# A change to a kernel

A Trainium2 kernel in raw Bass. Each change is traced through the code before it is run; then its result is given, and at the end why.

## The inputs

From the reference program:

~~~python
D_MODEL = 1024
BATCH = 1
SEQ = 256
DEPTH = 2
N_MEM = 256
EPS = 1e-6
Q_BLOCK = 128
FFN_DIM = 2816
A_HEADS = 4
A_Q_LORA = 384
A_KV_LORA = 256
A_NOPE = 128
A_ROPE = 64
A_V = 128
ROPE_BASE = 10000.0
B_HEADS = 4
B_HEAD_DIM = 128
B_WIDTH = B_HEADS * B_HEAD_DIM
B_CONV = 4
B_CHUNK = 128
C_HEADS = 8
C_Q_LORA = 384
C_KV_LORA = 256
C_NOPE = 128
C_V = 128
IDX_HEADS = 8
IDX_DIM = 64
TOPK_MAX = 256
X_HEADS = 4
X_HEAD_DIM = 128
AB_IN = A_Q_LORA + A_KV_LORA + A_ROPE + 3 * B_WIDTH
AB_SPLITS = (A_Q_LORA, A_Q_LORA + A_KV_LORA, A_Q_LORA + A_KV_LORA + A_ROPE,
             A_Q_LORA + A_KV_LORA + A_ROPE + B_WIDTH, A_Q_LORA + A_KV_LORA + A_ROPE + 2 * B_WIDTH)
AB_MIX = A_HEADS * A_V + B_WIDTH
C_IN = C_Q_LORA + C_KV_LORA + IDX_HEADS * IDX_DIM + IDX_DIM + IDX_HEADS
C_SPLITS = (C_Q_LORA, C_Q_LORA + C_KV_LORA, C_Q_LORA + C_KV_LORA + IDX_HEADS * IDX_DIM,
            C_Q_LORA + C_KV_LORA + IDX_HEADS * IDX_DIM + IDX_DIM)
N_EVEN = (DEPTH + 1) // 2
~~~

The reference program's inputs, by name, type and shape:

~~~text
x: float32 [1, 256, 1024]
mem: float32 [1, 256, 1024]
positions: int32 [1, 256]
norm_g: float32 [2, 8, 1024]
mem_norm_g: float32 [2, 1024]
ffn_w_gate: float32 [2, 2, 1024, 2816]
ffn_w_up: float32 [2, 2, 1024, 2816]
ffn_w_down: float32 [2, 2, 2816, 1024]
xa_wq: float32 [2, 1024, 512]
xa_wk: float32 [2, 1024, 512]
xa_wv: float32 [2, 1024, 512]
xa_wo: float32 [2, 512, 1024]
ab_w_in: float32 [1, 1024, 2240]
ab_w_out: float32 [1, 1024, 1024]
mla_cq_g: float32 [1, 384]
mla_ckv_g: float32 [1, 256]
mla_w_uq: float32 [1, 384, 768]
mla_w_ukv: float32 [1, 256, 1024]
ml_conv_w: float32 [1, 4, 512]
ml_conv_b: float32 [1, 512]
ml_wq: float32 [1, 4, 128, 128]
ml_wk: float32 [1, 4, 128, 128]
ml_w_gates: float32 [1, 1536, 8]
ml_b_gates: float32 [1, 8]
ml_gn_g: float32 [1, 512]
ml_skip: float32 [1, 512]
c_w_in: float32 [1, 1024, 1224]
c_w_out: float32 [1, 1024, 1024]
c_cq_g: float32 [1, 384]
c_ckv_g: float32 [1, 256]
c_w_uq: float32 [1, 384, 1024]
c_w_uk: float32 [1, 8, 256, 128]
c_w_uv: float32 [1, 8, 256, 128]
~~~

## The kernel

This version passes the check below. Parts that the changes do not touch are left out, as marked.

~~~python
import numpy as np
import concourse.bass as bass
from concourse import mybir
from contextlib import ExitStack
F32, F32R, I32 = mybir.dt.float32, mybir.dt.float32r, mybir.dt.int32
ALU, ACT, AX = mybir.AluOpType, mybir.ActivationFunctionType, mybir.AxisListType
P = 128
TOK, D, L = 256, 1024, 2
NT, KT = TOK // P, D // P
FF = 2816
PAIRS = FF // (2 * P)
EPS = 1e-6
HD = 128
ROPE, HALF = 64, 32
# ... lines 15 to 21 left out
CH = 2048
RING = 4
RAWS = 2
BANKS = 4
INS = ['x', 'mem', 'positions', 'norm_g', 'mem_norm_g', 'ffn_w_gate', 'ffn_w_up', 'ffn_w_down', 'xa_wq', 'xa_wk',
       'xa_wv', 'xa_wo', 'ab_w_in', 'ab_w_out', 'mla_cq_g', 'mla_ckv_g', 'mla_w_uq', 'mla_w_ukv', 'ml_conv_w',
       'ml_conv_b', 'ml_wq', 'ml_wk', 'ml_w_gates', 'ml_b_gates', 'ml_gn_g', 'ml_skip', 'c_w_in', 'c_w_out',
       'c_cq_g', 'c_ckv_g', 'c_w_uq', 'c_w_uk', 'c_w_uv']
def weight_chunks(A):
    out = []
    def cols(w, c0, c1):
        return w[:, c0:c1].rearrange("(k p) n -> p k n", p=P)
    def add(name, *parts, split=True, down=False):
        out.append((name, parts, split, down))
    def fill(s):
        if s in FILL:
            n, l, i = FILL[s][1], int(FILL[s][2]), int(FILL[s][4])
            add(FILL[s], cols(A[f'xa_w{n}'][l], 256 * i, 256 * (i + 1)))
    def ffn(s):
        fill(s)
        l, j = s // 4, (s % 4) // 2
        g, u, d = A['ffn_w_gate'][l, j], A['ffn_w_up'][l, j], A['ffn_w_down'][l, j]
        def up(p):
            add(f"G{s}.{p}", cols(g, 2 * P * p, 2 * P * (p + 1)))
            add(f"U{s}.{p}", cols(u, 2 * P * p, 2 * P * (p + 1)))
        up(0)
        for p in range(PAIRS):
# ... lines 49 to 57 stand in the diff
            i = int(name[4])
            add(name, cols(A[f'xa_w{name[1]}'][l], 256 * i, 256 * (i + 1)))
        rows(f"xo{l}", A['xa_wo'][l])
    ffn(0)
    fill(1)
    w = A['ab_w_in'][0]
    for name, c0, c1 in AB_COLS[:7]:
        add(name, cols(w, c0, c1))
    uq = [cols(A['mla_w_uq'][0], 384 * i, 384 * (i + 1)) for i in range(2)]
    add("ua", *uq, *(A[n][0].rearrange("h p n -> p h n") for n in ('ml_wq', 'ml_wk')), split=False)
# ... lines 68 to 74 stand in the diff
    fill(5)
    for name, *parts in C_COLS:
        add(name, *[cols(A['c_w_in'][0], c0, c1) for c0, c1 in parts])
    uq = [cols(A['c_w_uq'][0], 512 * i, 512 * (i + 1)) for i in range(2)]
    uk, uv = ([A[n][0, 4 * i:4 * (i + 1)].rearrange("h (k p) n -> p (h k) n", p=P) for i in range(2)]
              for n in ('c_w_uk', 'c_w_uv'))
    add("ca", *uq, uk[0], split=False)
    add("cb", uk[1], *uv, split=False)
    rows("co", A['c_w_out'][0])
# ... lines 84 to 86 left out
AB_COLS = [("ab.0", 0, 256), ("ab.1", 256, 512), ("ab.2", 448, 704), ("xm.0", 704, 960), ("xm.1", 960, 1216),
           ("vm.0", 1216, 1472), ("vm.1", 1472, 1728), ("og.0", 1728, 1984), ("og.1", 1984, 2240)]
C_COLS = [("c.0", (0, 256)), ("c.1", (256, 512)), ("c.2", (512, 640), (1096, 1224)), ("qi.0", (640, 896)),
          ("qi.1", (896, 1152))]
UNITS = [("mla", t, i) for t in range(NT) for i in range(2)]
UNITS += [("xa0", t, i) for t in range(NT) for i in range(2)]
UNITS += [("dsa", t, i) for t in range(NT) for i in range(4)]
UNITS += [("xa1", t, i) for t in range(NT) for i in range(2)]
# ... lines 95 to 101 stand in the diff
def units_of(key):
    return [u for u, unit in enumerate(UNITS) if unit[0] == key]
def bank_uses():
    out = []
# ... lines 106 to 108 left out
    def ffn(s):
        fill(s)
        out.extend(f"{w}{s}.{p}{j}" for p in range(PAIRS) for w in "GU" for j in "ab")
    def names(text):
        out.extend(text.split())
# ... lines 114 to 131 stand in the diff
    fill(5)
    names("c.0 c.1 c.2 qi.0 kiT qi.1")
    out.extend(SPARSE.format(*units_of("dsa")).split())
    cross(1, 6)
# ... lines 136 to 138 left out
SPARSE = """
    rel0.0 rel0.1 rel1.0 rel1.1 ccqT.0 ccqT.1 cckvT rel0.2 rel0.3 cuq.0.0 rel1.2 rel1.3 cuk.0 cuq.0.1
    score{0} cuk.1 cuv.0.0 score{1} cuq.1.0 pT{0} cuk.2 cuv.1.0 pv{0} score{2} pT{1} cuq.1.1 cuk.3 pv{1} cuv.0.1
    score{3} pT{2} cuv.1.1 pv{2} score{4} pT{3} pv{3} score{5} pT{4} score{6} pv{4} pT{5} score{7} pv{5} pT{6}
    pv{6} pT{7} pv{7}"""
# ... lines 144 to 153 left out
def build(nc, A, out):
    ctx = ExitStack()
    with ctx:
# ... lines 157 to 160 left out
        raw = sb("raw", [P, RAWS, CH])
        w_ring = sb("w_ring", [P, RING, 2, CH], F32R)
        w_hi, w_lo = w_ring[:, :, 0, :], w_ring[:, :, 1, :]
# ... lines 164 to 166 left out
        h_hi, h_lo = h_both[:, :, 0, :], h_both[:, :, 1, :]
        m_hi = sb("m_hi", [P, KT, TOK], F32R)
        m_lo = sb("m_lo", [P, KT, TOK], F32R)
# ... lines 170 to 181 left out
        xcT, ogT = shared[:, 0], shared[:, 1]
# ... lines 183 to 229 left out
        pT = work[:, 2048:3072].rearrange("p (a h k n) -> p a h k n", a=2, h=2, k=2)
# ... lines 231 to 250 left out
        scT = vmT.rearrange("p h n -> p (h n)").rearrange("p (t h n) -> p t h n", t=NT, h=4)
        sq = flat(V[:, 1, :, :]).rearrange("p (g n) -> p g n", g=8)
        state = flat(mkT)[:, 0:520].rearrange("p (h n) -> p h n", h=4)
# ... lines 254 to 257 left out
        score = vaug[:, :, :, :].rearrange("p a b c -> p (a b c)")[:, 0:512].rearrange("p (t n) -> p t n", t=NT)
        dmask = xmT[:, :, :].rearrange("p a b -> p (a b)")[:, 0:512].rearrange("p (t n) -> p t n", t=NT)
        chunks = weight_chunks(A)
        C = {c[0]: n for n, c in enumerate(chunks)}
        n_split, n_down, seen_s, seen_d = [], [], 0, 1
        for _, _, split, down in chunks:
# ... lines 264 to 277 left out
        split_hi = sem("split_hi")
        split_lo = sem("split_lo")
        down_done = sem("down_done")
# ... lines 281 to 319 left out
        og_done = sem("og_done")
# ... lines 321 to 329 left out
        freed, count = {}, [0] * BANKS
# ... lines 331 to 341 left out
        def size(c):
            parts = chunks[c][1]
            return parts[0].shape[1], sum(part.shape[2] for part in parts)
# ... lines 345 to 349 left out
        def raw_of(c):
            return (n_split[c] - 1) % RAWS
        def landed(c, i=0):
            name, _, split, _ = chunks[c]
            if not split:
                return resident_full[name], landings[c]
            return raw_full[raw_of(c)], landings[c] + 16 * (3 * TURN // RAWS) * i
        def used(c):
            name, _, _, down = chunks[c]
            if down:
                return down_done, n_down[c]
            return full(name + "b" if name[0] in "GU" else LAST_USE.get(name, name))
# ... lines 362 to 366 left out
        CW, CB, GN, SK, CQ, CKV, CCQ, CCKV, MG = 0, 16, 20, 24, 28, 31, 33, 36, 38
        NP = MG + L * KT
        def mem_gain(name, k):
            c = MG + int(name[2]) * KT + k
            return pcol[:, c:c + 1]
# ... lines 372 to 383 left out
        def _(sp):
            sp.dma_start(grow[:, :], A['norm_g'].rearrange("l j (k p) -> (l j k) p", p=P)).then_inc(gain_load, 16)
            for t in range(NT):
                sp.dma_start(x[:, t, :], A['x'][0, P * t:P * (t + 1), :]).then_inc(x_load[t], 16)
            def load_first(half):
                o = slice(4 * half, 4 * (half + 1))
                dst = raw[:, 0, :].rearrange("p (k n) -> p k n", k=KT)
                sp.dma_start(dst[:, o, :], chunks[0][1][0][:, o, :]).then_inc(raw_full[0] if half else first_load, 16)
# ... lines 392 to 414 left out
            def load_resident(c):
                sp.wait_ge(*used(c - RING))
                n0 = 0
                for part in chunks[c][1]:
                    k, n = part.shape[1], part.shape[2]
                    sp.dma_start(w_raw[:, c % RING, n0:n0 + k * n].rearrange("p (k n) -> p k n", k=k), part)\
                        .then_inc(resident_full[chunks[c][0]], 16)
                    n0 += k * n
            def load_ffn(s):
# ... lines 424 to 427 left out
                for c in range(max(c0, 1), c1):
                    load(c)
                    if c == 1:
                        sp.dma_start(stage, A['mem'][0].rearrange("(t p) n -> p t n", p=P)).then_inc(mem_load, 16)
# ... lines 432 to 465 left out
        def _(pool):
# ... lines 467 to 502 left out
            with nc.allow_non_contiguous_dma(reason="256 positions, 96 gate rows"):
                pool.dma_start(pos_i[:, :], A['positions'].rearrange("a (t p) -> p (a t)", p=P)).then_inc(pos_load, 16)
                pool.dma_start(w_gates[:, :, :], A['ml_w_gates'][0].rearrange("(k p) n -> p k n", p=P))\
                    .then_inc(gates_load, 16)
            pool.dma_start(b_gates[:, :], A['ml_b_gates'].to_broadcast([P, 8])).then_inc(gates_load, 16)
# ... lines 508 to 544 left out
        def _(pe):
# ... lines 546 to 556 left out
            def ready(name):
                pe.wait_ge(*freed[name])
# ... lines 559 to 562 left out
            def resident(name):
                c, part = C[RESIDENT[name][0]], RESIDENT[name][1]
                pe.wait_ge(*landed(c))
# ... lines 566 to 577 left out
            def token_terms_by_part(c, o, t, gate=None):
                k_, n = size(c)
                pe.wait_ge(split_hi, n_split[c])
# ... lines 581 to 598 left out
            def first_features(name, s):
                c = C[name]
                pe.wait_ge(split_hi, n_split[c])
# ... lines 602 to 624 left out
            def first_gate(name, s):
                c = C[name]
                pe.wait_ge(*((first_hi, 1) if s == 0 else (split_hi, n_split[c])))
# ... lines 628 to 630 left out
                for half in range(2):
                    if half:
                        pe.wait_ge(split_hi, n_split[c])
# ... lines 634 to 683 left out
            def token_major(name, a_hi, a_lo):
                hi, lo = weights(C[name])
                n = size(C[name])[1]
                out_ = take(name)
                for t in range(NT):
                    last = token_terms(out_[:, 256 * t:256 * t + n], hi, lo, a_hi, a_lo, t)
                filled(name, last)
# ... lines 691 to 741 left out
            def down_tile(c, t, a_hi, a_lo, first, final, i=0):
                hi, lo = weights(c, i)
                for k in range(2):
                    ah, al = a_hi[:, k, P * t:P * (t + 1)], a_lo[:, k, P * t:P * (t + 1)]
                    for a, w in ((ah, hi), (ah, lo), (al, hi)):
                        for half in range(2):
                            last = nc.tensor.matmul(
                                psum[:, 2 * t + half, :], a, w[:, k, 512 * half:512 * (half + 1)],
                                start=(first and k == 0 and a is ah and w is hi),
                                stop=(final and k == 1 and a is al))
                return last
            def down(c, a_hi, a_lo, first, i=0):
                for t in range(NT):
                    last = down_tile(c, t, a_hi, a_lo, first, False, i)
                last.then_inc(down_done, 1)
            def down_by_part(c, a_hi, a_lo):
                k_, n = size(c)
                hi, lo = (w[:, c % RING, 0:k_ * n].rearrange("p (k n) -> p k n", k=k_) for w in (w_hi, w_lo))
                pe.wait_ge(split_hi, n_split[c])
# ... lines 761 to 773 left out
                last.then_inc(down_done, 1)
            def last_downs_0(pair, first=False, ready=None):
# ... lines 776 to 780 left out
                down_tile(c, 0, a_hi, a_lo, first and len(pair) == 1, True).then_inc(y0_full, 1)
            def last_downs_1(pair, s, first=False, ready=None):
                for half in range(2):
                    for n, (c, a_hi, a_lo) in enumerate(pair):
# ... lines 785 to 790 left out
                        if half:
                            last.then_inc(down_done, 1)
# ... lines 793 to 799 left out
            def input_transposes(s, t, halves=(0, 1)):
# ... lines 801 to 805 left out
                for k in [4 * half + j for half in halves for j in range(4)]:
# ... lines 807 to 811 left out
                    if (s, t, k) == (0, 0, 0):
                        ins.then_inc(down_done, 1)
                    if k % 4 == 3:
                        ins.then_inc(turned[t], 1)
            def ffn(s):
# ... lines 817 to 880 left out
                down_tile(c1, 0, *a1, False, True).then_inc(y0_full, 1)
                down_half(c1, 1, 0, *a1, False, True).then_inc(y1_half, 1)
                down_half(c0, 1, 1, *a0, False, False).then_inc(down_done, 1)
                down_half(c1, 1, 1, *a1, False, True).then_inc(down_done, 1)
                if s == 3:
                    input_transposes(s + 1, 0)
            def down_rows(name, i, first=False):
                down(C[f"{name}.{i}"], h_hi[:, 2 * i:2 * i + 2], h_lo[:, 2 * i:2 * i + 2], first)
            def last_rows(name, n):
                return [(C[f"{name}.{i}"], h_hi[:, 2 * i:2 * i + 2], h_lo[:, 2 * i:2 * i + 2]) for i in (n - 2, n - 1)]
            def scores(u):
                kind, t, pair = UNITS[u]
                name = f"score{u}"
                out_ = take(name)
                keys = XK if kind[:2] == "xa" else KTs
                n = P * key_tiles(u)
                for j in range(2):
                    h = 2 * pair + j
                    o = out_[:, TOK * j:TOK * j + n]
                    rot = kind == "mla"
                    last = nc.tensor.matmul(o, QT[:, h, P * t:P * (t + 1)], keys[:, h, 0:n], start=True, stop=not rot)
                    if rot:
                        last = nc.tensor.matmul(o, qrT[:, pair, P * t:P * (t + 1)], krT[:, j, 0:n],
                                                start=False, stop=True)
                filled(name, last)
            def prob_transposes(u):
                pe.wait_ge(prob_done, u + 1)
                transposes(f"pT{u}", [p_sb[:, u % 2, j, P * k:P * (k + 1)] for j in range(2)
                                      for k in range(key_tiles(u))])
            def values(u):
                kind, t, pair = UNITS[u]
                ready(f"pT{u}")
                out_ = take(f"pv{u}")
                n = key_tiles(u)
                for j in range(2):
                    h = 2 * pair + j
                    for k in range(n):
                        v = (XV[:, k, HD * h:HD * (h + 1)] if kind[:2] == "xa"
                             else V[:, h // 4, k, HD * (h % 4):HD * (h % 4 + 1)])
                        last = nc.tensor.matmul(out_[:, P * j:P * (j + 1)], v, pT[:, u % 2, j, k, :],
                                                start=(k == 0), stop=(k == n - 1))
                filled(f"pv{u}", last)
            def up(name, tiles, rows=P):
                out_ = take(name)
                for cols, terms in tiles:
                    for n, (a, b) in enumerate(terms):
                        last = nc.tensor.matmul(out_[0:rows, cols], a, b, start=(n == 0), stop=(n == len(terms) - 1))
                filled(name, last)
            def cross(l, s):
                u0, u1, u2, u3 = units_of(f"xa{l}")
                begin(s)
                first_features(f"xq{l}.0", s)
                feature_major(f"xq{l}.1", h_hi, h_lo)
                ready(f"xq{l}.0")
                scores(u0)
# ... lines 936 to 949 stand in the diff
                ready(f"xv{l}.1")
                values(u0)
                values(u1)
                pair = last_rows(f"xo{l}", 2)
                ready(f"pv{u0}")
                last_downs_0(pair, True, ready=lambda: ready(f"pv{u1}"))
                prob_transposes(u2)
                prob_transposes(u3)
                values(u2)
                values(u3)
                ready(f"pv{u2}")
                last_downs_1(pair, s, True, ready=lambda: ready(f"pv{u3}"))
# ... lines 962 to 969 left out
            token_major("ab.2", h_hi, h_lo)
            feature_major("xm.0", h_hi, h_lo)
            feature_major("xm.1", h_hi, h_lo)
            token_major("vm.0", h_hi, h_lo)
            token_major("vm.1", h_hi, h_lo)
# ... lines 975 to 1025 left out
            up("gT", [(slice(0, TOK), [(w_gates[:, k, :], f) for k, f in enumerate(feats)])], rows=8)
            up("ktok", [(slice(HD * h, HD * (h + 1)), [(xcT[:, h, 0:P], w[:, h, :])]) for h in range(4)])
# ... lines 1028 to 1034 left out
            feature_major("og.0", h_hi, h_lo)
            pe.wait_ge(lf_done, 1)
            lf = small[:, 2:4, 0:4]
            up("cum", [(slice(0, 4), [(upper[:, :], lf[:, 0, :])]), (slice(4, 8), [(upper[:, :], lf[:, 1, :])]),
                       (slice(8, 12), [(ones[:, :], lf[:, 0, :])])])
            scores(2)
            scores(3)
            for t in range(NT):
                pe.wait_ge(diag_done, t + 1)
                up(f"arow.{t}", [(slice(0, 512), [(ones[:, :], dga[:, t].rearrange("p h n -> p (h n)"))])])
            feature_major("og.1", h_hi, h_lo)
            ready("v.0")
            ready("v.1")
            values(0)
            values(1)
            for t in range(NT):
                up(f"S.{t}", [(slice(P * h, P * (h + 1)), [(tile(mqT[:, h, :], t), tile(mkT[:, h, :], t))])
# ... lines 1052 to 1063 stand in the diff
            ready("state.0")
            ready("state.1")
            for i in range(2):
                up(f"qc.{i}", [(slice(256 * j, 256 * j + HD + 2),
                                [(mqT[:, 2 * i + j, P:2 * P], state[:, 2 * i + j, :])]) for j in range(2)])
            def numerators(t):
                ready(f"scT.{t}")
                for i in range(2):
                    up(f"num{t}.{i}", [(slice(256 * j, 256 * j + HD + 2),
                                              [(scT[:, t, 2 * i + j, :], vaug[:, t, 2 * i + j, :])])
# ... lines 1074 to 1087 stand in the diff
            cross(0, 2)
            ffn(3)
            ffn(4)
            mixer_begin(5, ["c.0", "c.1"])
            token_major("c.2", h_hi, h_lo)
            feature_major("qi.0", h_hi, h_lo)
            pe.wait_ge(ki_done, 1)
            transposes("kiT", [kk2[:, t, P * j:P * (j + 1)] for j in range(2) for t in range(NT)])
            def relevance(t, i):
                n = P * (t + 1)
                up(f"rel{t}.{i}", [(slice(TOK * j, TOK * j + n),
# ... lines 1099 to 1101 left out
            feature_terms(out_[:, 0:TOK], hi, lo, h_hi, h_lo, 0)
# ... lines 1103 to 1106 left out
            filled("qi.1", feature_terms(out_[:, TOK:2 * TOK], hi, lo, h_hi, h_lo, 1))
# ... lines 1108 to 1138 left out
            def output_rows(i, t):
                ready(f"pv{us[4 * t + i]}")
                last = down_tile(C[f"co.{i}"], t, h_hi[:, 2 * i:2 * i + 2], h_lo[:, 2 * i:2 * i + 2], i == 0, i == 3)
                if t == 1:
                    last.then_inc(down_done, 1)
# ... lines 1144 to 1194 left out
            ready(f"pv{us[6]}")
            last_downs_1(last_rows("co", 4), 5, ready=lambda: ready(f"pv{us[7]}"))
# ... lines 1197 to 1200 left out
        def _(act):
            done = [0]
            nxt = [0]
            def link(ins):
# ... lines 1205 to 1210 stand in the diff
                name = chunks[c][0]
                if not isinstance(i, int) and name[0] == "G":
                    act.wait_ge(down_done, n_down[c + 2] - 2 + TURN * i)
                elif c >= RING:
                    s, v = used(c - RING)
                    act.wait_ge(s, v + (0 if s is down_done else 4 * TURN // BANKS) * i)
                if name[:2] in ("xk", "xv"):
                    for j in range(KT):
                        o = slice(n * j, n * (j + 1))
                        ins = nc.scalar.activation(w_hi[:, c % RING, o], raw[:, raw_of(c), o], ACT.Copy,
                                                   scale=mem_gain(name, j))
                    ins.then_inc(split_hi, 1)
                    return
                nc.scalar.activation(w_hi[:, c % RING, 0:k * n], raw[:, raw_of(c), 0:k * n], ACT.Copy)\
                    .then_inc(split_hi, 1)
            def split_to(c):
                while nxt[0] <= min(c, len(chunks) - 1):
                    if chunks[nxt[0]][2]:
                        hi_half(nxt[0])
                    nxt[0] += 1
            def evacuate(name, dst, src=None, func=ACT.Copy, scale=1.0):
                act.wait_ge(*full(name))
                nc.scalar.activation(dst, bank(name) if src is None else src, func, scale=scale)\
# ... lines 1234 to 1241 left out
            def input_hi(s, t, halves=(0, 1)):
                for k in [4 * half + j for half in halves for j in range(4)]:
                    if k % 4 == 0:
                        act.wait_ge(turned[t], 2 * s + k // 4 + 1)
                    ins = nc.scalar.activation(h_hi[:, k, P * t:P * (t + 1)], y[:, t, P * k:P * (k + 1)], ACT.Copy,
                                               scale=gain(s, k))
# ... lines 1248 to 1298 left out
            def ffn(s):
# ... lines 1300 to 1323 left out
                nc.scalar.activation(rbc, psum[:, 0, 0:TOK], ACT.Copy).then_inc(rbc_done, 1)
                if s == 0:
                    act.wait_ge(par_full, 1)
                    nc.scalar.activation(pcol[:, 0:NP], psum[:, 1, 0:NP], ACT.Copy).then_inc(par_done, 1)
# ... lines 1328 to 1340 left out
            def mem_hi():
                act.wait_ge(mem_full, 1)
                for b in range(4):
                    nc.scalar.activation(m_hi[:, 2 * b:2 * b + 2, :].rearrange("p a n -> p (a n)"), psum[:, b, :],
                                         ACT.Copy).then_inc(mem_hi_done, 1)
            def exps(u):
# ... lines 1347 to 1349 left out
                for j in range(2):
                    n = P * key_tiles(u)
                    src = bank(f"score{u}")[:, TOK * j:TOK * j + n] if xa else s_sb[:, u % 2, j, 0:n]
                    ins = nc.scalar.activation(p_sb[:, u % 2, j, 0:n], src, ACT.Exp, bias=nmax[:, u, j:j + 1],
                                               scale=query_scale(u) if xa else 1.0, accum_out=esum[:, u, j:j + 1])
                ins.then_inc(exp_done, 1)
            def prob_copy(u):
                n = key_tiles(u)
                src = bank(f"pT{u}")[:, 0:TOK * n]
                if n == 1:
                    evacuate(f"pT{u}", pT[:, u % 2, :, 0, :], src.rearrange("p (h n) -> p h n", h=2))
                else:
                    evacuate(f"pT{u}", pT[:, u % 2].rearrange("p h k n -> p (h k n)"), src)
            def output_hi(u):
                kind, t, pair = UNITS[u]
                act.wait_ge(*full(f"pv{u}"))
                nc.scalar.activation(h_hi[:, 2 * pair:2 * pair + 2, P * t:P * (t + 1)],
                                     bank(f"pv{u}")[:, 0:2 * P].rearrange("p (h n) -> p h n", h=2), ACT.Copy)\
                    .then_inc(o_hi_done, 1)
            def evacuate_memory(name):
                i = int(name[-1])
                if name[:2] == "xk":
                    evacuate(name, XK[:, 2 * i:2 * i + 2, :].rearrange("p h n -> p (h n)"))
                else:
                    evacuate(name, XV[:, :, 256 * i:256 * (i + 1)], bank(name).rearrange("p (t n) -> p t n", t=NT))
            def cross(l, s):
                u0, u1, u2, u3 = units_of(f"xa{l}")
                xv = XA_FILL[l]
                split_to(C[xv[0]])
                evacuate(f"xq{l}.0", QT[:, 0:2, :].rearrange("p h n -> p (h n)"))
                split_to(C[xv[0]] + 1)
                evacuate(f"xq{l}.1", QT[:, 2:4, :].rearrange("p h n -> p (h n)"))
                exps(u0)
                exps(u1)
# ... lines 1384 to 1397 stand in the diff
                split_to(C[f"xo{l}.1"] + 1)
                prob_copy(u2)
                prob_copy(u3)
                last = C[f"xo{l}.1"]
                square_half(s, last, 0, 0)
                output_hi(u2)
                output_hi(u3)
# ... lines 1405 to 1408 left out
            first = slice(0, CH // 2)
# ... lines 1410 to 1412 left out
            nc.scalar.activation(w_hi[:, 0, first], raw[:, 0, first], ACT.Copy).then_inc(first_hi, 1)
            for t in range(NT):
                input_hi(0, t, [1])
            act.wait_ge(*landed(0))
            nc.scalar.activation(w_hi[:, 0, CH // 2:CH], raw[:, 0, CH // 2:CH], ACT.Copy).then_inc(split_hi, 1)
            nxt[0] = 1
# ... lines 1419 to 1454 left out
            for name, k in (("cqT.0", 0), ("cqT.1", 2), ("ckvT", 3)):
                n = 1 if name == "cqT.1" else 2
                act.wait_ge(*full(name))
                for j in range(n):
                    ins = nc.scalar.activation(latT[:, k + j, :], bank(name)[:, TOK * j:TOK * (j + 1)], ACT.Copy,
                                               scale=pcol[:, CQ + k + j:CQ + k + j + 1])
# ... lines 1461 to 1482 left out
            split_to(C["og.0"])
# ... lines 1484 to 1487 left out
            prob_copy(0)
            prob_copy(1)
            act.wait_ge(gate_abs, 1)
            link(nc.scalar.activation(small[:, 4:6, 0:4], small[:, 4:6, 0:4], ACT.Exp, scale=-1.0))
            nc.scalar.activation(small[:, 6:8, 0:4], small[:, 4:6, 0:4], ACT.Ln, bias=1.0).then_inc(gate_exp, 1)
            split_to(C["og.1"])
            def output_gate(i):
                evacuate(f"og.{i}", ogT[:, 2 * i:2 * i + 2, :].rearrange("p h n -> p (h n)"))
            split_to(C["abo.0"])
            output_gate(0)
            exps(2)
            exps(3)
            split_to(C["abo.1"])
            for t in range(NT):
                act.wait_ge(dm_done, t + 1)
# ... lines 1503 to 1521 stand in the diff
                act.wait_ge(*full(f"qc.{i}"))
                for j in range(2):
                    h = 2 * i + j
# ... lines 1525 to 1535 stand in the diff
            split_to(C["abo.3"])
            for i in range(2):
# ... lines 1538 to 1543 stand in the diff
            ffn(4)
            for i in range(2):
                split_to(C[f"c.{i}"] + 2)
                evacuate(f"c.{i}", lat[:, :, 256 * i:256 * (i + 1)],
                         bank(f"c.{i}").rearrange("p (t n) -> p t n", t=NT))
# ... lines 1549 to 1569 left out
            for name, k in (("ccqT.0", 0), ("ccqT.1", 2), ("cckvT", 3)):
                n = 1 if name == "ccqT.1" else 2
                act.wait_ge(*full(name))
                for j in range(n):
                    ins = nc.scalar.activation(latT[:, k + j, :], bank(name)[:, TOK * j:TOK * (j + 1)], ACT.Copy,
                                               scale=pcol[:, CCQ + k + j:CCQ + k + j + 1])
# ... lines 1576 to 1600 left out
            prob_copy(us[1])
# ... lines 1602 to 1604 left out
            output_hi(us[1])
            latent_values(0, 1)
            prob_copy(us[2])
# ... lines 1608 to 1610 left out
            output_hi(us[2])
            prob_copy(us[3])
            exps(us[4])
            split_to(C["co.2"])
            output_hi(us[3])
            prob_copy(us[4])
# ... lines 1617 to 1619 left out
            output_hi(us[4])
            prob_copy(us[5])
            output_hi(us[5])
            exps(us[7])
            prob_copy(us[6])
            square_half(5, C["co.3"], 0, 0)
            square_half(5, C["co.3"], 0, 1)
            output_hi(us[6])
            prob_copy(us[7])
            split_to(C["co.3"] + 1)
            output_hi(us[7])
# ... lines 1631 to 1637 stand in the diff
            lf, ax_, e1, bc, a_ = sm[:, 2:4, 0:4], sm[:, 4:6, 0:4], sm[:, 6:8, 0:4], sm[:, 8:10, 0:4], sm[:, 10:12, 0:4]
            btot, mj = sm[:, 8, 4:8], sm[:, 12:14, 0:4]
            w0, mnew = sm[:, 12, 4:8], sm[:, 13, 4:8]
            split_to(C["og.0"])
            dve.wait_ge(*freed["vm.0"])
            dve.wait_ge(*freed["vm.1"])
            nc.vector.tensor_reduce(vaug[:, :, :, HD + 1:HD + 2].rearrange("p t h n -> p t (h n)"),
                                    vaug[:, :, :, 0:HD], AX.X, ALU.add)
            row_max(0)
            row_max(1)
            normalise(0)
            normalise(1)
            dve.wait_ge(gates_load, 32)
            dve.wait_ge(*full("gates"))
            nc.vector.tensor_tensor(gts[:, :, :], bank("gates")[:, 0:16].rearrange("p (t n) -> p t n", t=NT),
                                    b_gates[:, :].unsqueeze(1).to_broadcast([P, NT, 8]), ALU.add)\
# ... lines 1654 to 1662 left out
            split_to(C["og.1"])
            split_to(C["abo.0"])
# ... lines 1665 to 1676 left out
            for t in range(NT):
# ... lines 1678 to 1682 left out
                nc.vector.tensor_tensor(Dm[:, t], row, tri, ALU.add).then_inc(freed[name][0], 1)
                dve.wait_ge(*freed[name])
                link(nc.vector.tensor_reduce(mj[:, t, :], Dm[:, t], AX.X, ALU.max))
                if t == 0:
                    link(nc.vector.tensor_scalar(w0, w0, 0.0, None, ALU.max))
                    link(nc.vector.tensor_tensor(mnew, btot, w0, ALU.add))
# ... lines 1689 to 1692 left out
                if t == 0:
                    normalise(2)
                    normalise(3)
            output_lo(0)
            output_lo(1)
# ... lines 1698 to 1700 left out
            link(nc.vector.tensor_tensor(ex[:, 1, :].rearrange("p (t n) -> p t n", t=NT), bc, mj, ALU.add))
# ... lines 1702 to 1706 left out
            for t in range(NT):
                name = f"S.{t}"
                dve.wait_ge(decay_done, t + 1)
                dve.wait_ge(*full(name))
                nc.vector.scalar_tensor_tensor(sc[:, t], bank(name).rearrange("p (h n) -> p h n", h=4), HD ** -0.5,
                                               Dm[:, t], ALU.mult, ALU.mult).then_inc(freed[name][0], 1)
# ... lines 1713 to 1721 stand in the diff
                    dve.wait_ge(*full(name))
                    src = bank(name).rearrange("p (h n) -> p h n", h=2)[:, :, 0:HD + 2]
                    dst = nd[:, t, 2 * i:2 * i + 2, :]
                    if t == 0:
                        nc.vector.tensor_copy(dst, src).then_inc(freed[name][0], 1)
                    else:
                        dve.wait_ge(*freed[f"qc.{i}"])
                        nc.vector.tensor_tensor(dst, src, qcs[:, 2 * i:2 * i + 2, :], ALU.add)\
# ... lines 1730 to 1738 left out
            nc.vector.tensor_scalar(mean, nsum, -1.0 / HD, None, ALU.mult).then_inc(mean_done, 1)
            link(nc.vector.scalar_tensor_tensor(den, dsum, -1.0, dsum, ALU.mult, ALU.max))
            link(nc.vector.tensor_tensor(den, den, en, ALU.max))
            link(nc.vector.reciprocal(den, den))
# ... lines 1743 to 1754 stand in the diff
                nc.vector.tensor_tensor(otmp[:, h:h + 2, :], otmp[:, h:h + 2, :], ogT[:, h:h + 2, :], ALU.mult)\
                    .then_inc(out_hi, 1)
                dve.wait_ge(out_hi, i + 1)
            def normed(i):
                name = f"hnT.{i}"
                dve.wait_ge(*full(name))
                for j in range(2):
                    h = 2 * i + j
                    ins = nc.vector.scalar_tensor_tensor(otmp[:, h, :], bank(name)[:, TOK * j:TOK * (j + 1)],
                                                         pcol[:, GN + h:GN + h + 1], xcT[:, h, :], ALU.mult, ALU.add)
                ins.then_inc(freed[name][0], 1)
                dve.wait_ge(*freed[name])
            def gated_lo(i):
                output_counts[0] += 1
                dve.wait_ge(o_hi_done, output_counts[0])
                nc.vector.tensor_tensor(h_lo[:, 4 + 2 * i:6 + 2 * i, :], otmp[:, 2 * i:2 * i + 2, :],
                                        h_hi[:, 4 + 2 * i:6 + 2 * i, :].bitcast(F32), ALU.subtract).then_inc(out_f, 1)
# ... lines 1772 to 1777 left out
            split_to(C["abo.3"])
        output_counts = [0]
        @block.vector
        def _(dve):
            done = [0]
            nxt = [0]
# ... lines 1784 to 1787 left out
            def lo_half(c, i=0, j0=0, j1=None):
                k, n = size(c)
                dve.wait_ge(split_hi, n_split[c] + 3 * TURN * i)
                name = chunks[c][0]
                if name[:2] in ("xk", "xv"):
                    for j in range(j0, KT if j1 is None else j1):
                        o = slice(n * j, n * (j + 1))
                        ins = nc.vector.scalar_tensor_tensor(w_lo[:, c % RING, o], raw[:, raw_of(c), o],
                                                             mem_gain(name, j), w_hi[:, c % RING, o].bitcast(F32),
# ... lines 1797 to 1802 stand in the diff
            def split_to(c):
                while nxt[0] <= min(c, len(chunks) - 1):
                    if chunks[nxt[0]][2]:
                        lo_half(nxt[0])
                    nxt[0] += 1
# ... lines 1808 to 1811 left out
            def input_lo(s, t, halves=(0, 1)):
                for k in [4 * half + j for half in halves for j in range(4)]:
                    if k % 4 == 0:
                        dve.wait_ge(h_hi_done, 4 * s + (2 * t + k // 4 if s else t + k // 4 * 2) + 1)
                    o = (slice(None), k, slice(P * t, P * (t + 1)))
                    ins = nc.vector.scalar_tensor_tensor(h_lo[o], y[:, t, P * k:P * (k + 1)], gain(s, k),
                                                         h_hi[o].bitcast(F32), ALU.mult, ALU.subtract)
# ... lines 1819 to 1822 left out
            def gained(s, t, halves=(0, 1)):
                for half in halves:
                    o = slice(512 * half, 512 * (half + 1))
# ... lines 1826 to 1829 left out
            def residual(s, t):
# ... lines 1831 to 1833 left out
                for half in range(2) if t else ():
                    o = slice(512 * half, 512 * (half + 1))
                    nc.vector.scalar_tensor_tensor(x[:, t, o], stage[:, t, o], rstd[:, n, t:t + 1], x[:, t, o],
                                                   ALU.mult, ALU.add).then_inc(x_done[t] if half else x1_half, 1)
                if t == 0:
                    nc.vector.scalar_tensor_tensor(x[:, t, :], stage[:, t, :], rstd[:, n, t:t + 1],
                                                   x[:, t, :], ALU.mult, ALU.add).then_inc(x_done[t], 1)
# ... lines 1841 to 1972 left out
            def row_max(u):
# ... lines 1974 to 1985 left out
                scale = (HD + ROPE) ** -0.5 if kind == "mla" else HD ** -0.5
# ... lines 1987 to 1991 left out
            def normalise(u):
                dve.wait_ge(exp_done, u + 1)
                ins = nc.vector.reciprocal(einv[:, u, :], esum[:, u, :])
                if UNITS[u][0][:2] == "xa":
                    ins.then_inc(freed[f"score{u}"][0], 1)
                    dve.wait_ge(*freed[f"score{u}"])
# ... lines 1998 to 2003 left out
            def output_lo(u):
                kind, t, pair = UNITS[u]
                output_counts[0] += 1
                dve.wait_ge(o_hi_done, output_counts[0])
                o = (slice(None), slice(2 * pair, 2 * pair + 2), slice(P * t, P * (t + 1)))
                nc.vector.tensor_tensor(h_lo[o], bank(f"pv{u}")[:, 0:2 * P].rearrange("p (h n) -> p h n", h=2),
                                        h_hi[o].bitcast(F32), ALU.subtract).then_inc(freed[f"pv{u}"][0], 1)
            def cross(l, s):
                u0, u1, u2, u3 = units_of(f"xa{l}")
# ... lines 2013 to 2049 left out
            dve.wait_ge(split_hi, 1)
# ... lines 2051 to 2068 left out
            nc.vector.tensor_scalar(a1, a1, float(np.pi / 2), None, ALU.add).then_inc(sin_args, 1)
# ... lines 2070 to 2074 left out
            link(nc.vector.tensor_scalar(cos[:, :, :], cos[:, :, :], 1.0, None, ALU.add))
# ... lines 2076 to 2082 left out
            for i in range(2):
                dve.wait_ge(*freed[f"xm.{i}"])
                for h in (2 * i, 2 * i + 1):
                    link(nc.vector.tensor_scalar(ogT[:, h, :], xmT[:, h, 0:TOK], pcol[:, CW + h:CW + h + 1],
                                                 pcol[:, CB + h:CB + h + 1], ALU.mult, ALU.add))
                    for j in range(1, 4):
                        c = CW + 4 * j + h
                        ins = nc.vector.scalar_tensor_tensor(ogT[:, h, :], xmT[:, h, j:j + TOK], pcol[:, c:c + 1],
                                                             ogT[:, h, :], ALU.mult, ALU.add)
# ... lines 2092 to 2100 left out
            nc.vector.tensor_tensor(rtmp[:, 1], x2, c_, ALU.mult)
            nc.vector.tensor_tensor(rout[:, :, 0:5, 0:HALF], x1, c_, ALU.mult)
            link(nc.vector.tensor_tensor(rout[:, :, 0:5, HALF:ROPE], x1, s_, ALU.mult))
            nc.vector.tensor_tensor(rout[:, :, 0:5, 0:HALF], rout[:, :, 0:5, 0:HALF], rtmp[:, 0], ALU.subtract)
# ... lines 2105 to 2111 stand in the diff
            ffn(4)
            for i in range(3):
                split_to(C[f"c.{i}"] + 2)
            dve.wait_ge(*full("c.2"))
# ... lines 2116 to 2132 left out
            def relevance(t, i):
                w, n = P * (t + 1), RELEVANCE.index((t, i))
                dve.wait_ge(*freed[f"rel{t}.{i}"])
                for j in range(2):
                    acc = cmask[:, t, 0:w] if (i, j) == (0, 0) else score[:, t, 0:w]
                    ins = nc.vector.scalar_tensor_tensor(score[:, t, 0:w], rel[:, n % 2, j, 0:w],
                                                         iw[:, t, 2 * i + j:2 * i + j + 1], acc, ALU.mult, ALU.add)
# ... lines 2140 to 2198 left out
def kernel(**inputs):
# ... lines 2200 to 2202 left out
    arrays, A = {}, {}
    for name in INS:
        a = np.ascontiguousarray(inputs[name])
        arrays[f"in_{name}"] = a
        A[name] = nc.dram_tensor(f"in_{name}", a.shape, mybir.dt.from_np(a.dtype), kind="ExternalInput").ap()
# ... lines 2208 to 2211 left out
~~~

## The check

Each version is built for the chip and then run in the instruction-level simulator with its race detector on. The run must end, and the outputs must be finite and agree with the reference within bounds. A version can fail by a data race, a semaphore race, a deadlock, NaN or inf, wrong values, a read of memory that it has not written, or a refusal by the build. The simulator fills memory that was never written with NaN and refuses most reads of bytes that still belong to an earlier tile.

## Change 1, to the kernel above

~~~diff
--- before.py
+++ after.py
@@ -49,9 +49,9 @@
             if p + 1 < PAIRS:
                 up(p + 1)
             add(f"D{s}.{p}", d[2 * P * p:2 * P * (p + 1)].rearrange("(k p) n -> p k n", p=P), down=True)
-    def rows(name, w):
+    def rows(name, w, first=0):
         for i in range(w.shape[0] // (2 * P)):
-            add(f"{name}.{i}", w[2 * P * i:2 * P * (i + 1)].rearrange("(k p) n -> p k n", p=P), down=True)
+            add(f"{name}.{i + first}", w[2 * P * i:2 * P * (i + 1)].rearrange("(k p) n -> p k n", p=P), down=True)
     def cross(l, s):
         fill(s)
         for name in [f"xq{l}.0", f"xq{l}.1"] + XA_FILL[l]:
@@ -68,7 +68,10 @@
     add("ub", cols(A['mla_w_ukv'][0], 0, 1024), split=False)
     for name, c0, c1 in AB_COLS[7:]:
         add(name, cols(w, c0, c1))
-    rows("abo", A['ab_w_out'][0])
+    wo = A['ab_w_out'][0]
+    rows("abo", wo[0:4 * P])
+    add("xv0.0", cols(A['xa_wv'][0], 0, 256))
+    rows("abo", wo[4 * P:8 * P], 2)
     cross(0, 2)
     ffn(3)
     ffn(4)
@@ -95,7 +98,7 @@
 FILL = {3: (0, 0), 4: (0, 1), 5: (1, 0), 6: (1, 1), 7: (2, 0)}
 DSA_SPLITS = {1: "co.1", 3: "co.2", 5: "co.3"}
 FILL = {1: "xk0.0", 2: "xk0.1", 3: "xk1.0", 4: "xk1.1", 6: "xv1.0"}
-XA_FILL = [["xv0.0", "xv0.1"], ["xv1.1"]]
+XA_FILL = [["xv0.1"], ["xv1.1"]]
 def key_tiles(u):
     kind, t, _ = UNITS[u]
     return NT if kind[:2] == "xa" else t + 1
@@ -114,18 +117,16 @@
     def cross(l, s):
         u = units_of(f"xa{l}")
         fill(s)
-        xv = XA_FILL[l]
-        out.extend([f"xq{l}.0", f"xq{l}.1", f"score{u[0]}", f"score{u[1]}"] +
-                   ([f"score{u[2]}", xv[0]] if l else [xv[0], f"score{u[2]}"]) + [f"pT{u[0]}"] +
-                   xv[1:] + [f"pT{u[1]}", f"score{u[3]}", f"pv{u[0]}", f"pv{u[1]}",
+        out.extend([f"xq{l}.0", f"xq{l}.1", f"score{u[0]}", f"score{u[1]}", f"score{u[2]}", XA_FILL[l][0],
+                    f"pT{u[0]}", f"pT{u[1]}", f"score{u[3]}", f"pv{u[0]}", f"pv{u[1]}",
                     f"pT{u[2]}", f"pT{u[3]}", f"pv{u[2]}", f"pv{u[3]}"])
     out.append("gains")
     ffn(0)
     fill(1)
     names("ab.0 ab.1 ab.2 xm.0 xm.1 vm.0 vm.1 cqT.0 cqT.1 ckvT uqn.0 uqr.0 uqn.1 uqr.1 kT.0 kT.1 v.0 v.1 "
           "rT.0 rT.1 mq.0 mq.1 mk.0 mk.1 vmT.0 vmT.1 score0 score1 gT ktok gates pT0 pT1 og.0 cum "
-          "score2 score3 arow.0 arow.1 og.1 pv0 pv1 S.0 S.1 pT2 pT3 state.0 state.1 pv2 pv3 scT.0 scT.1 qc.0 qc.1 "
-          "num0.0 num0.1 num1.0 num1.1 hnT.0 hnT.1")
+          "score2 score3 arow.0 arow.1 og.1 pv0 pv1 S.0 S.1 pT2 pT3 state.0 state.1 scT.0 scT.1 qc.0 qc.1 "
+          "num0.0 num0.1 num1.0 num1.1 pv2 pv3 hnT.0 hnT.1 xv0.0")
     cross(0, 2)
     ffn(3)
     ffn(4)
@@ -936,14 +937,9 @@
                 ready(f"xq{l}.1")
                 scores(u1)
                 xv = XA_FILL[l]
-                if l:
-                    scores(u2)
+                scores(u2)
                 token_major(xv[0], m_hi, m_lo)
-                if not l:
-                    scores(u2)
                 prob_transposes(u0)
-                for name in xv[1:]:
-                    token_major(name, m_hi, m_lo)
                 prob_transposes(u1)
                 scores(u3)
                 ready(f"xv{l}.0")
@@ -1052,12 +1048,15 @@
                               for h in range(4)])
             prob_transposes(2)
             prob_transposes(3)
+            def output_tile(i, t):
+                ready(f"pv{2 * t + i}")
+                rows = (h_hi[:, 2 * i:2 * i + 2], h_lo[:, 2 * i:2 * i + 2])
+                return down_tile(C[f"abo.{i}"], t, *rows, i == 0, False)
+            output_tile(0, 0)
             pe.wait_ge(kw_done, 1)
             for i in range(2):
                 up(f"state.{i}", [(slice(256 * j, 256 * j + HD + 2),
                                    [(kw[:, 2 * i + j, :], vaug[:, 0, 2 * i + j, :])]) for j in range(2)])
-            values(2)
-            values(3)
             for t in range(NT):
                 pe.wait_ge(sc_done, t + 1)
                 transposes(f"scT.{t}", [sc[:, t, h, :] for h in range(4)])
@@ -1074,14 +1073,15 @@
                                              for j in range(2)])
             numerators(0)
             numerators(1)
-            ready("pv3")
-            down_rows("abo", 0, True)
-            rows = (h_hi[:, 2:4], h_lo[:, 2:4], False, False)
-            down_tile(C["abo.1"], 0, *rows)
+            values(2)
+            values(3)
+            output_tile(1, 0)
+            output_tile(0, 1).then_inc(down_done, 1)
+            output_tile(1, 1).then_inc(down_done, 1)
             pe.wait_ge(hn_done, 1)
             for i in range(2):
                 transposes(f"hnT.{i}", [hh[:, 4 * t + 2 * i + j, :] for j in range(2) for t in range(NT)])
-            down_tile(C["abo.1"], 1, *rows).then_inc(down_done, 1)
+            token_major("xv0.0", m_hi, m_lo)
             pe.wait_ge(out_f, 1)
             last_downs_0(last_rows("abo", 4), ready=lambda: pe.wait_ge(out_f, 2))
             last_downs_1(last_rows("abo", 4), 1)
@@ -1205,6 +1205,14 @@
                 done[0] += 1
                 ins.then_inc(act_chain, 1)
                 act.wait_ge(act_chain, done[0])
+            def memory_pieces(c, j0, j1):
+                n = size(c)[1]
+                for j in range(j0, j1):
+                    o = slice(n * j, n * (j + 1))
+                    ins = nc.scalar.activation(w_hi[:, c % RING, o], raw[:, raw_of(c), o], ACT.Copy,
+                                               scale=mem_gain(chunks[c][0], j))
+                if j1 == KT:
+                    ins.then_inc(split_hi, 1)
             def hi_half(c, i=0):
                 k, n = size(c)
                 act.wait_ge(*landed(c, i))
@@ -1384,14 +1392,9 @@
                 split_to(C[xv[0]] + 2)
                 evacuate_memory(xv[0])
                 prob_copy(u0)
-                if l:
-                    prob_copy(u1)
+                prob_copy(u1)
                 exps(u2)
                 split_to(C[f"xo{l}.1"])
-                for name in xv[1:]:
-                    evacuate_memory(name)
-                if not l:
-                    prob_copy(u1)
                 output_hi(u0)
                 output_hi(u1)
                 exps(u3)
@@ -1503,19 +1506,26 @@
                 nc.scalar.activation(Dm[:, t].rearrange("p h n -> p (h n)"), Dm[:, t].rearrange("p h n -> p (h n)"),
                                      ACT.Exp).then_inc(decay_done, 1)
                 if t == 0:
+                    c = C["xv0.0"]
+                    act.wait_ge(*landed(c))
+                    act.wait_ge(*used(c - RING))
+                    memory_pieces(c, 0, 1)
                     output_gate(1)
                     output_hi(0)
                     output_hi(1)
+                    memory_pieces(c, 1, 4)
             act.wait_ge(ex_in, 1)
             nc.scalar.activation(small[:, 18:20, :], small[:, 16:18, :], ACT.Exp).then_inc(ex_done, 1)
             prob_copy(2)
             prob_copy(3)
-            split_to(C["abo.2"])
+            act.wait_ge(*freed["og.1"])
+            og = ogT[:, :, :].rearrange("p h n -> p (h n)")
+            nc.scalar.activation(og, og, ACT.Sigmoid).then_inc(og_done, 1)
+            memory_pieces(c, 4, KT)
+            nxt[0] = c + 1
             for i in range(2):
                 evacuate(f"state.{i}", state[:, 2 * i:2 * i + 2, :],
                          bank(f"state.{i}").rearrange("p (h n) -> p h n", h=2)[:, :, 0:HD + 2])
-            output_hi(2)
-            output_hi(3)
             for t in range(NT):
                 evacuate(f"scT.{t}", scT[:, t].rearrange("p h n -> p (h n)"))
             for i in range(2):
@@ -1525,11 +1535,12 @@
                     ins = nc.scalar.activation(qcs[:, h, :], bank(f"qc.{i}")[:, 256 * j:256 * j + HD + 2], ACT.Copy,
                                                scale=small[:, 18, 4 + h:5 + h])
                 ins.then_inc(freed[f"qc.{i}"][0], 1)
-            act.wait_ge(*freed["og.1"])
-            og = ogT[:, :, :].rearrange("p h n -> p (h n)")
-            nc.scalar.activation(og, og, ACT.Sigmoid).then_inc(og_done, 1)
+            split_to(C["abo.2"])
+            output_hi(2)
             act.wait_ge(mean_done, 1)
             for g in range(8):
+                if g == 4:
+                    output_hi(3)
                 ins = nc.scalar.activation(sq[:, g, :], nd[:, g // 4, g % 4, 0:HD], ACT.Square,
                                            bias=small[:, 21, g:g + 1], accum_out=small[:, 22, g:g + 1])
             ins.then_inc(dev_done, 1)
@@ -1538,6 +1549,8 @@
                 act.wait_ge(out_hi, i + 1)
                 nc.scalar.activation(h_hi[:, 4 + 2 * i:6 + 2 * i, :], otmp[:, 2 * i:2 * i + 2, :], ACT.Copy)\
                     .then_inc(o_hi_done, 1)
+                if i == 0:
+                    evacuate_memory("xv0.0")
             boundary(1, C["abo.3"])
             cross(0, 2)
             ffn(3)
@@ -1631,7 +1644,7 @@
             boundary(5, C["co.3"])
             cross(1, 6)
             ffn(7)
-        def mlstm_and_mla(dve, link, split_to, row_max, normalise, output_lo):
+        def mlstm_and_mla(dve, link, split_to, lo_half, row_max, normalise, output_lo):
             def heads(a, n=HD):
                 return a.unsqueeze(2).to_broadcast([P, 4, n])
             sm = small
@@ -1713,9 +1726,6 @@
                 dve.wait_ge(*freed[name])
                 nc.vector.tensor_copy(sm[:, 20, 0:1], sm[:, 18, 0:1]).then_inc(sc_done, 1)
             split_to(C["abo.1"])
-            output_lo(2)
-            output_lo(3)
-            split_to(C["abo.2"])
             for t in range(NT):
                 for i in range(2):
                     name = f"num{t}.{i}"
@@ -1743,12 +1753,19 @@
             link(nc.vector.tensor_tensor(sm[:, 23, :], den, den, ALU.mult))
             dve.wait_ge(mean_done, 1)
             link(nc.vector.tensor_tensor(hh, ndg[:, :, 0:HD], groups(mean), ALU.add))
+            output_lo(2)
+            c = C["xv0.0"]
+            lo_half(c, j1=3)
+            output_lo(3)
             dve.wait_ge(dev_done, 1)
             link(nc.vector.scalar_tensor_tensor(sm[:, 22, :], sm[:, 22, :], 1.0 / HD, sm[:, 23, :], ALU.mult, ALU.mult))
             nc.vector.tensor_scalar(sm[:, 20, :], sm[:, 22, :], EPS, None, ALU.add).then_inc(var_done, 1)
+            lo_half(c, j0=3, j1=7)
             dve.wait_ge(vrstd_done, 1)
             link(nc.vector.tensor_tensor(sm[:, 15, :], sm[:, 15, :], den, ALU.mult))
             nc.vector.tensor_tensor(hh, hh, groups(sm[:, 15, :]), ALU.mult).then_inc(hn_done, 1)
+            lo_half(c, j0=7)
+            split_to(C["abo.2"])
             dve.wait_ge(og_done, 1)
             def gated(i):
                 h = 2 * i
@@ -1797,6 +1814,7 @@
                                                              ALU.mult, ALU.subtract)
                     if j1 is None:
                         ins.then_inc(split_lo, 1)
+                        nxt[0] = max(nxt[0], c + 1 if j0 else 0)
                     return
                 nc.vector.tensor_tensor(w_lo[:, c % RING, 0:k * n], raw[:, raw_of(c), 0:k * n],
                                         w_hi[:, c % RING, 0:k * n].bitcast(F32), ALU.subtract).then_inc(split_lo, 1)
@@ -2105,7 +2123,7 @@
             link(nc.vector.tensor_tensor(rout[:, :, 0:5, HALF:ROPE], rout[:, :, 0:5, HALF:ROPE], rtmp[:, 1], ALU.add))
             nc.vector.memset(rout[:, :, 5:7, :], 0.0)
             nc.vector.tensor_copy(rout[:, :, 7, :], rout[:, :, 4, :]).then_inc(rope_done, 1)
-            mlstm_and_mla(dve, link, split_to, row_max, normalise, output_lo)
+            mlstm_and_mla(dve, link, split_to, lo_half, row_max, normalise, output_lo)
             boundary(1, C["abo.3"])
             cross(0, 2)
             ffn(3)
~~~

### Trace

1. Hunks in diff order.
- `rows` gains `first`. The `abo` chunks become two calls with `xv0.0` between them.
- `XA_FILL[0]` drops `xv0.0`.
- `bank_uses`: cross order becomes uniform, `pv2 pv3` move after `num1.1`, `xv0.0` follows `hnT.1`.
- PE cross: `scores(u2)` always precedes `token_major(xv[0])`.
- PE mixer: `output_tile` on PSUM banks 0-3, late `values(2)`, `values(3)`, `token_major("xv0.0")`.
- ACT: `memory_pieces`, earlier Sigmoid on `ogT`, later `split_to(C["abo.2"])`, `output_hi(2)`, `output_hi(3)`, evacuation into XV.
- DVE: `lo_half` in pieces, later `output_lo(2)`, `output_lo(3)` and `abo.2`, and `nxt` set inside `lo_half`.

2. Chunk names. `wo[0:4 * P]` has 512 rows, so `rows` makes i=0,1: `abo.0`, `abo.1`. The second call with `first=2` makes `abo.2`, `abo.3` from rows 512-1023. `xv0.0` takes columns 0-256 of `xa_wv[0]`, as the cross loop gave it. The total count is unchanged, so chunks from `xv0.1` on keep their indices.

3. Ring slots. Let `abo.0` be k. Then `abo.1` k+1, `xv0.0` k+2, `abo.2` k+3, `abo.3` k+4, `xk0.1` (from `fill(2)`) k+5, `xq0.0` k+6. Four back: `xv0.0` replaces `og.0` (k-2), `abo.2` replaces `og.1`, `abo.3` replaces `abo.0`, `xk0.1` replaces `abo.1`, `xq0.0` replaces `xv0.0`. ACT waits `used(c - RING)` in `hi_half`, and the new pieces have `act.wait_ge(*used(c - RING))` by hand. That wait is present, so w_hi is not overwritten under PE.

4. Raw slots, RAWS=2: og.0 a, og.1 b, abo.0 a, abo.1 b, xv0.0 a, abo.2 b, abo.3 a. `xv0.0` can load after `abo.0` is split; ACT and DVE both call `split_to(C["abo.0"])` before their t loops. So `act.wait_ge(*landed(c))` at t=0 waits on nothing later in program order. The SP load lines are left out.

5. Does split_hi count in order? ACT runs `split_to(C["abo.1"])` (nxt = k+2), pieces 0-1, 1-4, 4-8, and increments once, only at `j1 == KT`; `nxt[0] = c + 1` then skips the chunk. `split_to(C["abo.2"])` follows. One increment per chunk, in chunk order. ScalarE is strict FIFO, and the ordinary xk/xv loop likewise increments on its last piece.

6. DVE: pieces 0-3, 3-7, 7-8, each behind `dve.wait_ge(split_hi, n_split[c] ...)`. Only the last has `j1 is None`, so split_lo rises once and `nxt` becomes c+1; `split_to(C["abo.2"])` then starts at `abo.2`. With j0=0, `max(nxt[0], 0)` changes nothing. Could an older caller with j0 advance `nxt` itself too? Callers among the omitted lines cannot be checked; an assignment of c+1 would be harmless.

7. PSUM ring. PE takes after `S.1`: pT2, pT3, state.0-1, scT.0-1, qc.0-1, num0.0-num1.1, pv2, pv3, hnT.0-1, xv0.0. The list reads identically. Four back: pv2 waits num0.0, pv3 num0.1, hnT.0 num1.0, hnT.1 num1.1, xv0.0 pv2. In cross, PE takes xq, xq, score, score, score, xv, pT, pT, score, pv, pv, pT, pT, pv, pv, again the list. The count up to `ffn(3)` is unchanged, since `xv0.0` only moved.

8. `output_tile(i, t)` waits `pv{2 * t + i}`. UNITS puts mla (t, i) at u = 2t+i, so u=1 is t=0, heads 2-3. Tile (0,0) reads `h_hi[:, 0:2, 0:128]` and the same slice of `h_lo`, written by `output_hi(0)` and `output_lo(0)` respectively; the wait is the increment of `output_lo`. Its start flag clears banks 0 and 1 only (t=0), and tile (0,1) clears 2 and 3; `i == 0` supplies it once each. The PSUM notes of the Trainium skill say `first_mm` clears the whole bank, and nothing printed between these products writes banks 0-3; `bank(name)` itself is left out.

9. down_done: `output_tile(0, 1)` increments first, `output_tile(1, 1)` second. Tile (1,0) precedes both, and PE matmuls complete in program order, so the counts mean `abo.0` then `abo.1` done.

10. Deadlock walk. PE's early tile (0,0) needs DVE `output_lo(0)`, hence ACT `output_hi(0)`, hence `pv0`, which PE issued earlier, and `og.1`, also earlier. DVE before `output_lo(0)` needs arow.0-1 and exps(2),(3); all are ahead of tile (0,0). No cycle.

11. Next stretch. ACT reaches `output_hi(2)` after qc; PE `values(2)` needs num0.0 freed by DVE, and the DVE num loop no longer waits for `abo.2`. `output_lo(2)` follows `mean_done`; ACT's `output_hi(3)` at g=4 needs `mean_done`, already raised, while DVE `output_lo(3)` precedes `dve.wait_ge(dev_done, 1)`. `output_counts` runs 1,2,3,4 in the same order as ACT's o_hi_done, then 5,6 for gated.

12. Could ACT's `split_to(C["abo.3"])` block something that DVE needs? It needs raw slot a, so `lo_half(c, j0=7)`, which stands behind `vrstd_done`. ACT's printed lines from `dev_done` to the gated loop hold only that split, so ACT does not make `vrstd_done` there; its producer is left out. It also needs down_done for `abo.0`: PE needs pv1, pv2 only, both released by then. `abo.2`'s hi was done before `output_hi(2)`. It closes on the printed lines.

13. Tail: PE `xv0.0` needs split_lo, raised just after `hn_done`. PE then waits out_f. ACT after i=0 waits full `xv0.0`, which depends on nothing from ACT after `split_to(C["abo.3"])`. Afterwards i=1 proceeds. In cross, `ready(f"xv{l}.0")` sees that evacuation.

14. Sigmoid early: `output_gate(1)` precedes it on ACT, with `freed["og.1"]` awaited; og.0's part was evacuated earlier still. The DVE reader waits og_done. No printed access to `ogT` falls between.

15. Lifetimes. `values(2)` and `values(3)` now read `pT` (`work[:, 2048:3072]`) and `V[:, 0]` after numerators. ACT's `sq` lies in `V[:, 1]`, disjoint since h//4 = 0 for mla. Does `nd`, `qcs` or `hh` overlay those work columns? Their declarations are left out. Likewise XV is now written during the mLSTM tail; `m_hi` and `m_lo` stay live for later `xv` chunks, but XV's home is left out. No printed line shows an overlap.

16. DVE cross is unprinted. Layer 0's chunk order (x-fill, xq, xq, xv, xo, xo) now equals layer 1's, and ACT prob_copy/evacuation order matches PE's take order: score2, xv, pT0, pT1. ACT's `split_to(C[xv[0]] + 2)` reaches xo0.1, whose slot was `xq0.0`, already filled.

17. Weighing: counts, slots, ring orders and waits all close. The riskiest new access is the late read of `pT` in `values(3)`; its own copy is closed by `ready(f"pT{u}")`, while overlays stay unseen, and a data race there would be the first failure. The forecast is a pass.

Verdict before the run: it passes the check (chance of passing: 73 in 100).

### Result

The version passed the check. It also gave the right result on a Trainium2 chip.

## Why change 1 passed

A near version failed with a data race:

~~~text
RaceCondition: Single-core race (core 0)
WRITE(w_ring) without proper synchronization with prior op WRITE(w_ring) which is DVE instruction #296, but this WRITE is only synchronized with DVE instructions through #294.
[cut]
~~~

From that version to this one:

~~~diff
--- before.py
+++ after.py
@@ -1815,4 +1815,5 @@
                     if j1 is None:
                         ins.then_inc(split_lo, 1)
+                        nxt[0] = max(nxt[0], c + 1 if j0 else 0)
                     return
                 nc.vector.tensor_tensor(w_lo[:, c % RING, 0:k * n], raw[:, raw_of(c), 0:k * n],
~~~

The easiest place to break is the DVE count of split chunks. `split_to(C["abo.1"])` leaves `nxt` at the index of `xv0.0`. The pieces `j1=3`, `j0=3, j1=7` and `j0=7` then cover all 8 column groups outside `split_to`. Only the last has `j1 is None`, so `split_lo` rises once, and `nxt[0] = max(nxt[0], c + 1 if j0 else 0)` makes the following `split_to(C["abo.2"])` start at `abo.2`. The full call from `split_to` has j0 = 0, so the line changes nothing there. ACT does the same by hand with `nxt[0] = c + 1`.

The near version lacks only the DVE line. There `split_to(C["abo.2"])` calls `lo_half` on `xv0.0` again. The 8 groups of `w_lo`, a half of `w_ring`, are written a second time and `split_lo` gets a second increment for one chunk. The message shows a WRITE(w_ring) against a WRITE by DVE instruction #296, ordered only through #294. The pair is likely a repeated group and its first write; the message does not name the second instruction. That each chunk is split once comes from the code; that the unordered second write is refused comes from the message. The near version on a chip: not run.

The trace in hindsight. Step 6 decided it: it counts one `split_lo` increment and closes the repeat with `nxt` at c+1, the line that the near version lacks. Step 17 nevertheless ranks the late `pT` read as riskiest.

Step 12 is false in "PE needs pv1, pv2 only": `values(3)` also stands ahead of `output_tile(0, 1)`, and by step 7 `pv3` waits for `num0.1`; `abo.0` and `abo.1` must be split as well. No cycle follows.

Step 16 is false in "matches PE's take order: score2, xv, pT0, pT1": ACT runs `exps(u2)` after `prob_copy(u1)`, so score2 is last there.

Steps 4, 8, 12, 15 and 16 rest partly on left-out lines. The result settles the overlays of `pT` and XV, the SP loads and the unprinted DVE cross for this run.

To carry over. When a chunk's split is pulled out of a counter-driven loop and done in pieces, check on each engine that the counter passes that chunk before the loop is called again and that its semaphore rises once.
